# A change to a kernel

A Trainium2 kernel in raw Bass. Each change is traced through the code before it is run; then its result is given, and at the end why.

## The inputs

From the reference program:

~~~python
D_MODEL = 1024
BATCH = 1
SEQ = 1024
DEPTH = 2
DEC_BATCH = 8
DEC_SEQ = 1
PAST_LEN = 2048
PAGE_SIZE = 128
N_MIXERS = 2
N_MLA_LAYERS = (DEPTH + N_MIXERS - 1) // N_MIXERS
N_SWA_LAYERS = DEPTH // N_MIXERS
NORM_EPS = 1e-6
NEG_INF = -1e30
MLA_HEADS = 16
Q_LORA = 512
KV_LORA = 256
QK_NOPE = 128
QK_ROPE = 64
V_HEAD = 128
ROPE_THETA = 10000.0
MLA_QBLOCK = 128
MLA_WIDTH = MLA_HEADS * V_HEAD
MLA_IN = Q_LORA + KV_LORA + QK_ROPE + MLA_WIDTH
MLA_SCALE = 1.0 / math.sqrt(QK_NOPE + QK_ROPE)
SWA_HEADS = 16
SWA_KV_HEADS = 4
SWA_GROUP = SWA_HEADS // SWA_KV_HEADS
SWA_HEAD_DIM = 64
WINDOW = 128
SWA_Q = SWA_HEADS * SWA_HEAD_DIM
SWA_KV = SWA_KV_HEADS * SWA_HEAD_DIM
SWA_IN = 2 * SWA_Q + 2 * SWA_KV
SWA_SCALE = 1.0 / math.sqrt(SWA_HEAD_DIM)
kernel_name = 'hybrid_mla_swa_sink_decoder_step'
_drawn_inputs = setup_inputs
def setup_inputs(seed: int = 0) -> dict:
    key = jax.random.key(seed)
    ks = jax.random.split(key, 24)
    n_pages = PAST_LEN // PAGE_SIZE
    n_used = DEC_BATCH * n_pages
    n_phys = (5 * n_used + 3) // 4
    swa_buf = min(WINDOW, PAST_LEN)
    def nrm(k, shape, scale=1.0):
        return jax.random.normal(k, shape, jnp.float32) * scale
    def gain(k, shape):
        return 1.0 + 0.05 * jax.random.normal(k, shape, jnp.float32)
    perm = jax.random.permutation(ks[0], n_phys)
    page_table = perm[:n_used].reshape(DEC_BATCH, n_pages).astype(jnp.int32)
    return {
        'x_prompt': nrm(ks[1], (BATCH, SEQ, D_MODEL)),
        'x_sample': nrm(ks[2], (DEC_BATCH, DEC_SEQ, D_MODEL)),
        'cache_ckv': nrm(ks[3], (N_MLA_LAYERS, n_phys, PAGE_SIZE, KV_LORA)),
        'cache_kpe': nrm(ks[4], (N_MLA_LAYERS, n_phys, PAGE_SIZE, QK_ROPE)),
        'state_swa_k': nrm(ks[5], (N_SWA_LAYERS, DEC_BATCH, swa_buf, SWA_KV_HEADS, SWA_HEAD_DIM)),
        'state_swa_v': nrm(ks[6], (N_SWA_LAYERS, DEC_BATCH, swa_buf, SWA_KV_HEADS, SWA_HEAD_DIM)),
        'page_table': page_table,
        'pre_norm': gain(ks[7], (DEPTH, D_MODEL)),
        'post_norm': gain(ks[8], (DEPTH, D_MODEL)),
        'mla_w_in': nrm(ks[9], (N_MLA_LAYERS, D_MODEL, MLA_IN), D_MODEL ** -0.5),
        'mla_q_norm': gain(ks[10], (N_MLA_LAYERS, Q_LORA)),
        'mla_w_qb': nrm(ks[11], (N_MLA_LAYERS, Q_LORA, MLA_HEADS, QK_NOPE + QK_ROPE), Q_LORA ** -0.5),
        'mla_kv_norm': gain(ks[12], (N_MLA_LAYERS, KV_LORA)),
        'mla_w_uk': nrm(ks[13], (N_MLA_LAYERS, KV_LORA, MLA_HEADS, QK_NOPE), KV_LORA ** -0.5),
        'mla_w_uv': nrm(ks[14], (N_MLA_LAYERS, KV_LORA, MLA_HEADS, V_HEAD), KV_LORA ** -0.5),
        'mla_w_o': nrm(ks[15], (N_MLA_LAYERS, MLA_WIDTH, D_MODEL), MLA_WIDTH ** -0.5),
        'swa_w_in': nrm(ks[16], (N_SWA_LAYERS, D_MODEL, SWA_IN), D_MODEL ** -0.5),
        'swa_sinks': nrm(ks[17], (N_SWA_LAYERS, SWA_HEADS)),
        'swa_w_o': nrm(ks[18], (N_SWA_LAYERS, SWA_Q, D_MODEL), SWA_Q ** -0.5),
    }
def setup_inputs(seed=0):
    import zlib
    import numpy as np
    out = dict(_drawn_inputs(seed))
    spreads = {}
    factors = {}
    for name, (base, spread) in spreads.items():
        noise = np.random.default_rng([zlib.crc32(name.encode()), seed]).standard_normal(out[name].shape)
        drawn = base * np.exp(spread * noise) if base else spread * noise
        out[name] = __import__('jax').numpy.asarray(drawn.astype(out[name].dtype))
    for name, factor in factors.items():
        out[name] = (out[name] * factor).astype(out[name].dtype)
    return out
~~~

## The kernel

This version passes the check below. Parts that the changes do not touch are left out, as marked.

~~~python
from contextlib import ExitStack
import concourse.bass as bass
from concourse import mybir
P = 128
D = 1024
SEQ, DEC = 1024, 8
TOK = SEQ + DEC
NT = SEQ // P
KT = D // P
CH = TOK // 3
H = 16
QL, KVL, ROPE, NOPE = 512, 256, 64, 128
PAST, PAGE = 2048, 128
NPG = PAST // PAGE
# ... lines 15 to 19 left out
PGW = KVL + ROPE
# ... lines 21 to 26 left out
R32 = mybir.dt.float32r
# ... lines 28 to 31 left out
ds = bass.ds
def ge(eng, sem, value):
    if not isinstance(value, int) or value > 0:
        eng.wait_ge(sem, value)
def pairs(eng, n, body):
    body(0)
    if n > 1:
        with eng.Fori(1, n) as i:
            body(i)
# ... lines 41 to 69 left out
def job_matmuls(nc, w, slot, ps, bank, xh, xl, k0, start, stop):
    for k in range(KT):
        first, last = start and k == 0, stop and k == KT - 1
# ... lines 73 to 82 left out
def phase_mla_in(nc, a, g):
    ps = g.ps
    with ExitStack() as st:
        def sb(name, shape, dt=F32):
            return st.enter_context(nc.sbuf_tensor(name, shape, dt))
        def sem(name):
            return st.enter_context(nc.semaphore(name))
# ... lines 90 to 98 left out
        stat = sb("a_stat", [P, 2, 3])
        consts_in, consts_made = sem("a_consts_in"), sem("a_consts_made")
        x_in = [sem(f"a_x_in{u}") for u in range(2)]
        squared, rooted, inverted, scaled = sem("a_squared"), sem("a_rooted"), sem("a_inverted"), sem("a_scaled")
# ... lines 103 to 142 left out
        def _(act):
# ... lines 144 to 191 left out
            for c in range(6):
                ge(act, ss_done, c + 1)
                width = QL if c < 3 else KVL
# ... lines 195 to 332 left out
N_PT = sum(m + 1 for m in range(GRP))
N_BEFORE = [sum(k + 1 for k in range(m)) for m in range(GRP)]
def pt_bank(m, c):
    return 4 + (N_BEFORE[m] + c) % 2
def phase_mla_heads(nc, a, g):
    ps = g.ps
    with ExitStack() as st:
        def sb(name, shape, dt=F32):
            return st.enter_context(nc.sbuf_tensor(name, shape, dt))
        def sem(name):
            return st.enter_context(nc.semaphore(name))
# ... lines 344 to 351 left out
        prob = sb("b_prob", [P, 2, SEQ])
        pth, ptl = sb("b_pth", [P, NT * 2 * P], R32), sb("b_ptl", [P, NT * 2 * P], R32)
        ov, oh, ol = sb("b_ov", [P, 2, 2 * P]), sb("b_oh", [P, 2, 2 * P], R32), sb("b_ol", [P, 2, 2 * P], R32)
        stat = sb("b_stat", [P, 2, 4])
# ... lines 356 to 363 left out
        scored, maxed, exped, inverted, normed = (sem("b_scored"), sem("b_maxed"), sem("b_exped"),
                                                  sem("b_inverted"), sem("b_normed"))
        turned, pt_hi, pt_lo = sem("b_turned"), sem("b_pt_hi"), sem("b_pt_lo")
        mixed, gated, o_hi, o_lo = sem("b_mixed"), sem("b_gated"), sem("b_o_hi"), sem("b_o_lo")
# ... lines 368 to 388 left out
        def _(sp):
# ... lines 390 to 398 left out
            def body(i):
                for u in range(2):
                    load_gate(2 * i + u, u)
                    load(2 * i + u + 2)
# ... lines 403 to 407 left out
        def _(pool):
# ... lines 409 to 416 left out
            def cut_output(h, m):
# ... lines 418 to 420 left out
                nc.gpsimd.tensor_tensor(oh[:, v, :], ov[:, v, :], g.ones[:, 0:1].to_broadcast([P, 2 * P]),
                                        ALU.mult).then_inc(o_hi, 1)
# ... lines 423 to 443 left out
        def _(act):
            ge(act, mask_in, 16)
            nc.scalar.activation(maskr[:], mask[:], ACT.Copy).then_inc(mask_ok, 1)
            def project(h, u, j):
                what, c = PJ[j]
                n = N_PJ * h + j
                cols = slice(c * CH, (c + 1) * CH)
                if what == "qn":
                    ge(act, pj_done, n + 1)
                    if c == 2:
                        nc.scalar.activation(g.qs_nope[:, ds(h, 1), :].rearrange("p a n -> p (a n)"),
                                             ps[:, 7, CH - DEC:CH], ACT.Copy, scale=MLA_SCALE).then_inc(kept, 1)
                    nc.scalar.activation(qh[:, u, cols], ps[:, 7, 0:CH], ACT.Copy, scale=MLA_SCALE).then_inc(pj_hi, 1)
                elif what == "qr":
                    ge(act, pj_rot, 3 * h + c + 1)
                    nc.scalar.activation(qr[0:ROPE, u, cols], rot[:, 2, :], ACT.Copy, scale=MLA_SCALE).then_inc(pj_hi, 1)
                    if c == 2:
                        nc.scalar.activation(g.qs_rope[:, ds(h, 1), :].rearrange("p a n -> p (a n)"),
                                             rot[:, 2, CH - DEC:CH], ACT.Copy, scale=MLA_SCALE).then_inc(kept, 1)
# ... lines 463 to 466 left out
            def attend(h, u, what, m):
                if what == "score":
# ... lines 469 to 471 left out
                    nc.scalar.activation(prob[:, r, 0:keys],
                                         ps[:, 2 * r:2 * r + 2, :].rearrange("p b n -> p (b n)")[:, 0:keys],
                                         ACT.Exp, bias=stat[:, r, 0:1], accum_out=stat[:, r, 1:2]).then_inc(exped, 1)
                elif what == "turn":
                    ge(act, mixed, GRP * h + m)
                    for c in range(m + 1):
                        cols, n = (512 if c < m else 384), N_PT * h + N_BEFORE[m] + c
                        ge(act, turned, n + 1)
                        nc.scalar.activation(pth[:, c * 512:c * 512 + cols], ps[:, pt_bank(m, c), 0:cols], ACT.Copy).then_inc(pt_hi, 1)
            for j in range(N_PJ):
                project(0, 0, j)
            def body(i):
                for u in range(2):
                    h = 2 * i + u
                    head_steps(lambda what, m: attend(h, u, what, m), lambda j: project(h + 1, 1 - u, j))
            pairs(act, H // 2, body)
        @block.vector
        def _(dve):
            def project(h, u, j):
                what, c = PJ[j]
                n = N_PJ * h + j
                cols = slice(c * CH, (c + 1) * CH)
# ... lines 494 to 498 left out
                elif what == "qr":
                    ge(dve, pj_done, n + 1)
                    ge(dve, kept, 2 * h)
                    nc.vector.tensor_tensor(rot[:, 0, :], ps[0:ROPE, 7, 0:CH], g.cs[0:ROPE, cols], ALU.mult).then_inc(pj_mul, 1)
                    nc.vector.tensor_tensor(rot[:, 1, :], ps[ROPE:P, 7, 0:CH], g.cs[ROPE:P, cols], ALU.mult).then_inc(pj_mul, 1)
# ... lines 504 to 514 left out
            def norm(h, m):
                n, r, keys = Q_TILES * h + m, m % 2, (m + 1) * P
                ge(dve, exped, n + 1)
                nc.vector.reciprocal(stat[:, r, 2:3], stat[:, r, 1:2]).then_inc(inverted, 1)
                ge(dve, inverted, n + 1)
                nc.vector.tensor_scalar(prob[:, r, 0:keys], prob[:, r, 0:keys], stat[:, r, 2:3], None,
                                        ALU.mult).then_inc(normed, 1)
            def attend(i, u, what, m):
                h = 2 * i + u
                if what == "score":
                    n, r, keys = Q_TILES * h + m, m % 2, (m + 1) * P
                    ge(dve, scored, n + 1)
                    nc.vector.tensor_reduce(stat[:, r, 0:1],
                                            ps[:, 2 * r:2 * r + 2, :].rearrange("p b n -> p (b n)")[:, 0:keys],
                                            AX.X, ALU.max, negate=True).then_inc(maxed, 1)
# ... lines 530 to 532 left out
                elif what == "turn":
                    for c in range(m + 1):
                        cols, n = (512 if c < m else 384), N_PT * h + N_BEFORE[m] + c
# ... lines 536 to 539 left out
                else:
# ... lines 541 to 544 left out
                    nc.vector.tensor_tensor(ov[:, m % 2, :], ps[:, 6, 0:2 * P], gate[:, u, m * 2 * P:(m + 1) * 2 * P],
                                            ALU.mult).then_inc(gated, 1)
            for j in range(N_PJ):
                project(0, 0, j)
            def body(i):
                for u in range(2):
                    h = 2 * i + u
                    head_steps(lambda what, m: attend(i, u, what, m), lambda j: project(h + 1, 1 - u, j))
            pairs(dve, H // 2, body)
        @block.tensor
        def _(pe):
            def project(h, u, j):
# ... lines 557 to 573 left out
                else:
                    for t in range(4):
                        for k in range(2):
                            o = QW + 2 * P + k * P
                            cols = slice((4 * c + t) * P, (4 * c + t + 1) * P)
# ... lines 579 to 582 left out
            def attend(h, u, what, m):
# ... lines 584 to 601 left out
                elif what == "turn":
                    ge(pe, normed, Q_TILES * h + 2 * m + 2)
                    for c in range(m + 1):
                        n, bank = N_PT * h + N_BEFORE[m] + c, pt_bank(m, c)
                        ge(pe, pt_lo, n - 1)
                        for b in range(2):
                            for q in range(2):
# ... lines 609 to 611 left out
                                mm = nc.tensor.transpose(ps[:, bank, col:col + P],
                                                         prob[:, q, (2 * c + b) * P:(2 * c + b + 1) * P], g.ident[:])
                        mm.then_inc(turned, 1)
                else:
# ... lines 616 to 618 left out
                        ge(pe, pj_ready, N_PJ * (h + 1))
                    for k in range(2 * m + 2):
                        wide = 2 * P if k < 2 * m + 1 else P
                        col, v = k * 2 * P, slice(k * P, (k + 1) * P)
                        for x, (vt, pt) in enumerate(((vh, pth), (vh, ptl), (vl, pth))):
                            mm = nc.tensor.matmul(ps[:, 6, 2 * P - wide:2 * P], vt[:, u, v], pt[:, col:col + wide],
                                                  start=k == 0 and x == 0, stop=k == 2 * m + 1 and x == 2)
                    mm.then_inc(mixed, 1)
            ge(pe, mask_ok, 1)
            for j in range(N_PJ):
                project(0, 0, j)
            def body(i):
                for u in range(2):
# ... lines 632 to 637 stand in the diff
    with ExitStack() as st:
        def sb(name, shape, dt=F32):
# ... lines 640 to 710 stand in the diff
            ge(act, q_made, 1)
            for c in range(2):
                nc.scalar.activation(q_lat[:, c].rearrange("p b h -> p h b"),
                                     ps[:, 0, c * P:(c + 1) * P].rearrange("p (h b) -> p h b", b=DEC),
# ... lines 715 to 721 stand in the diff
                nc.scalar.activation(q_b[0:ROPE, u, 2, :], q_rot[:, ds(b, 1), :].rearrange("p a h -> p (a h)"),
                                     ACT.Copy).then_inc(b_copied, 1)
                nc.scalar.activation(k_b[:, u, 0:2], g.ckv_s[:, 0:2, ds(b, 1)].rearrange("p c a -> p (c a)"),
                                     ACT.Copy).then_inc(b_copied, 1)
                nc.scalar.activation(k_b[0:ROPE, u, 2:3], g.ckv_s[0:ROPE, 2, ds(b, 1)], ACT.Copy).then_inc(b_copied, 1)
                for c in range(4):
                    n, v = 4 * b + c, c % 2
# ... lines 729 to 751 stand in the diff
                    ge(dve, s_done, 5 * b + c - 1 if c > 1 else 5 * b - 3 + c)
# ... lines 753 to 805 stand in the diff
                    ge(pe, t_lat, n + 1)
                    ge(pe, t_rot, n + 1)
                    ge(pe, s_read, 5 * b + c)
                    if c == 0:
                        ge(pe, b_copied, 4 * (b + 1))
                    nc.tensor.matmul(ps[r, 6, :], q_b[:, u, 0, :], turned[:, v, 0, :], start=True, stop=False)
                    nc.tensor.matmul(ps[r, 6, :], q_b[:, u, 1, :], turned[:, v, 1, :], start=False, stop=False)
                    nc.tensor.matmul(ps[r, 6, :], q_b[0:ROPE, u, 2, :], turned[0:ROPE, v, 2, :], start=False,
                                     stop=True).then_inc(s_done, 1)
                turn(0)
                turn(1)
                score(0)
                turn(2)
                score(1)
# ... lines 820 to 857 stand in the diff
        w = Weights(nc, st, tag)
        read = st.enter_context(nc.semaphore(f"{tag}_read"))
        block = st.enter_context(nc.Block())
        @block.sync
        def _(sp):
            load_weights(nc, sp, w, a["w_tiles"], base, KT * halves)
        @block.gpsimd
        def _(pool):
            split_weights(nc, pool, w, g.ones, KT * halves)
        @block.scalar
        def _(act):
            def body(i):
                for u in range(2):
                    ge(act, w.used, halves * (2 * i + u + 1))
                    nc.scalar.activation(g.mt[:, ds(2 * i + u, 1), :].rearrange("p a (c n) -> p (a c) n", c=3),
                                         psum3(ps, u), ACT.Copy).then_inc(read, 1)
            pairs(act, KT // 2, body)
        @block.tensor
        def _(pe):
            def body(i):
                for u in range(2):
                    j = 2 * i + u
                    ge(pe, read, j - 1)
                    for s in range(halves):
                        slot = s if halves == 2 else u
                        ge(pe, w.split, halves * j + s + 1)
                        job_matmuls(nc, w, slot, ps, 3 * u, xh, xl, s * KT, s == 0, s == halves - 1).then_inc(w.used, 1)
            pairs(pe, KT // 2, body)
def phase_norms(nc, a, g, layer):
    ps, tag = g.ps, f"n{layer}"
    more = layer == 0
    with ExitStack() as st:
        def sb(name, shape, dt=F32):
            return st.enter_context(nc.sbuf_tensor(f"{tag}_{name}", shape, dt))
        def sem(name):
            return st.enter_context(nc.semaphore(f"{tag}_{name}"))
# ... lines 894 to 896 left out
        stat, stat2 = sb("stat", [P, 2, 3]), sb("stat2", [P, 2, 3])
        post_in, negated = sem("post_in"), sem("negated")
        res_in = [sem(f"res_in{u}") for u in range(2)]
        turned, squared, rooted, inverted, normed, summed = (sem("turned"), sem("squared"), sem("rooted"),
                                                             sem("inverted"), sem("normed"), sem("summed"))
# ... lines 902 to 927 left out
        if more:
            @block.gpsimd
            def _(pool):
                def body(i, u, rows):
                    t = 2 * i + u
                    ge(pool, x_hi, t + 1)
                    nc.gpsimd.tensor_tensor(g.xl[:, :, ds(t * P, rows)],
                                            x_g[:, u, :].rearrange("p (k n) -> p k n", k=KT)[:, :, 0:rows],
                                            g.xh[:, :, ds(t * P, rows)].bitcast(F32), ALU.subtract).then_inc(x_lo, 1)
                tiles(pool, body)
        @block.scalar
        def _(act):
# ... lines 940 to 947 left out
            def body(i, u, rows):
                t = 2 * i + u
                ge(act, turned, t + 1)
                nc.scalar.activation(junk[0:rows, :].rearrange("p (b n) -> p b n", b=2), ps[0:rows, 2 * u:2 * u + 2, :],
                                     ACT.Square, accum_out=stat[0:rows, u, 0:1]).then_inc(squared, 1)
                ge(act, squared, t + 1)
                ge(act, inverted, t - 1)
                nc.scalar.activation(stat[0:rows, u, 1:2], stat[0:rows, u, 0:1], ACT.Sqrt, scale=1.0 / D,
                                     bias=g.eps[0:rows]).then_inc(rooted, 1)
                store(i, u, rows)
                if more:
                    nc.scalar.activation(junk[0:rows], h1[0:rows, u, :], ACT.Square,
                                         accum_out=stat2[0:rows, u, 0:1]).then_inc(squared2, 1)
                    ge(act, squared2, t + 1)
                    ge(act, inverted2, t - 1)
                    nc.scalar.activation(stat2[0:rows, u, 1:2], stat2[0:rows, u, 0:1], ACT.Sqrt, scale=1.0 / D,
                                         bias=g.eps[0:rows]).then_inc(rooted2, 1)
                    ge(act, gained, t + 1)
                    nc.scalar.activation(g.xh[:, :, ds(t * P, rows)],
                                         x_g[:, u, :].rearrange("p (k n) -> p k n", k=KT)[:, :, 0:rows],
                                         ACT.Copy).then_inc(x_hi, 1)
# ... lines 969 to 972 left out
        def _(dve):
            ge(dve, post_in, 32 if more else 16)
            if more:
                nc.vector.tensor_scalar(g.nsinks[:], g.sinks[:], -1.0, None, ALU.mult).then_inc(negated, 1)
            def body(i, u, rows):
                t = 2 * i + u
                ge(dve, rooted, t + 1)
                nc.vector.reciprocal(stat[0:rows, u, 2:3], stat[0:rows, u, 1:2]).then_inc(inverted, 1)
                ge(dve, inverted, t + 1)
                nc.vector.scalar_tensor_tensor(out=y[0:rows, u, :].rearrange("p (b n) -> p b n", b=2),
                                               in0=ps[0:rows, 2 * u:2 * u + 2, :], scalar=stat[0:rows, u, 2:3],
                                               in1=post[0:rows].rearrange("p (b n) -> p b n", b=2),
                                               op0=ALU.mult, op1=ALU.mult).then_inc(normed, 1)
                ge(dve, normed, t + 1)
                ge(dve, res_in[u], 16 * (i + 1))
                ge(dve, stored[u], 16 * i)
                nc.vector.tensor_tensor(h1[0:rows, u, :], y[0:rows, u, :], res[0:rows, u, :], ALU.add).then_inc(summed, 1)
                if more:
                    ge(dve, rooted2, t + 1)
                    nc.vector.reciprocal(stat2[0:rows, u, 2:3], stat2[0:rows, u, 1:2]).then_inc(inverted2, 1)
                    ge(dve, inverted2, t + 1)
                    ge(dve, turned2, t - 1)
                    nc.vector.tensor_scalar(x_s[0:rows, u, :], h1[0:rows, u, :], stat2[0:rows, u, 2:3], None,
                                            ALU.mult).then_inc(scaled, 1)
                    ge(dve, turned2, t + 1)
                    ge(dve, x_lo, t - 1)
                    nc.vector.tensor_tensor(x_g[:, u, :].rearrange("p (k n) -> p k n", k=KT)[:, :, 0:rows],
                                            ps[:, 4 + 2 * u:6 + 2 * u, :].rearrange("p b (k n) -> p (b k) n", k=4)[:, :, 0:rows],
                                            g.gains[:, KT:2 * KT].unsqueeze(2).to_broadcast([P, KT, rows]),
                                            ALU.mult).then_inc(gained, 1)
# ... lines 1003 to 1024 left out
def phase_swa_in(nc, a, g):
    ps = g.ps
    NQ = 8
    with ExitStack() as st:
        def sb(name, shape, dt=F32):
            return st.enter_context(nc.sbuf_tensor(name, shape, dt))
        def sem(name):
            return st.enter_context(nc.semaphore(name))
# ... lines 1033 to 1035 left out
        hi, read, kept, zeroed = sem("f_hi"), sem("f_read"), sem("f_kept"), sem("f_zeroed")
# ... lines 1037 to 1047 left out
        def _(act):
            def query(i):
                for u in range(2):
# ... lines 1051 to 1053 left out
                    nc.scalar.activation(g.q_s[:, ds(j, 1), :].rearrange("p a n -> p (a n)"),
                                         ps[:, 3 * u + 2, CH - DEC:CH], ACT.Copy, scale=SWA_SCALE).then_inc(kept, 1)
                    nc.scalar.activation(chunks(q_h[:, u, :]), psum3(ps, u), ACT.Copy, scale=SWA_SCALE).then_inc(hi, 1)
# ... lines 1057 to 1115 left out
def phase_swa_attention(nc, a, g):
    ps = g.ps
# ... lines 1118 to 1120 left out
    with ExitStack() as st:
        def sb(name, shape, dt=F32):
            return st.enter_context(nc.sbuf_tensor(name, shape, dt))
        def sem(name):
            return st.enter_context(nc.semaphore(name))
# ... lines 1126 to 1130 left out
        prob = sb("s_prob", [P, 2, D])
# ... lines 1132 to 1134 left out
        stat = sb("s_stat", [P, 2, 4, 4])
# ... lines 1136 to 1141 left out
        scored, maxed, sunk, exped = sem("s_scored"), sem("s_maxed"), sem("s_sunk"), sem("s_exped")
        summed, inverted, normed = sem("s_summed"), sem("s_inverted"), sem("s_normed")
        turned, pt_hi, pt_lo, mixed, gated = (sem("s_turned"), sem("s_pt_hi"), sem("s_pt_lo"), sem("s_mixed"), sem("s_gated"))
# ... lines 1145 to 1228 left out
        def _(dve):
# ... lines 1230 to 1243 left out
            def tail(r, n):
                gp, ab, half = UNITS[n]
                unit, v, b = NU * r + n, n % 2, ab * 64
                ge(dve, pt_hi, unit + 1)
                nc.vector.tensor_tensor(ptl[:].rearrange("p (b n) -> p b n", b=2), ps[:, 4:6, :],
                                        pth[:].rearrange("p (b n) -> p b n", b=2).bitcast(F32), ALU.subtract).then_inc(pt_lo, 1)
                ge(dve, mixed, unit + 1)
                if ab == 0 and half == 0:
                    ge(dve, y_lo, 2 * r + gp - 1)
                nc.vector.tensor_tensor(ov[b:b + 64, gp, half * 512:(half + 1) * 512], ps[b:b + 64, 6 + v, :],
                                        gate[b:b + 64, gp, half * 512:(half + 1) * 512], ALU.mult).then_inc(gated, 1)
# ... lines 1255 to 1279 left out
        def _(pe):
# ... lines 1281 to 1316 left out
            def turn_and_mix(r, n):
# ... lines 1318 to 1334 left out
                mm.then_inc(mixed, 1)
# ... lines 1336 to 1342 left out
def phase_swa_samples(nc, a, g):
    ps = g.ps
    with ExitStack() as st:
        def sb(name, shape, dt=F32):
            return st.enter_context(nc.sbuf_tensor(name, shape, dt))
        def sem(name):
            return st.enter_context(nc.semaphore(name))
        ks, vs = sb("t_ks", [P, DEC, 256]), sb("t_vs", [P, DEC, 256])
        kst = sb("t_kst", [P, DEC, 2, P])
        sc_t, sc, pt = sb("t_sc_t", [P, P]), sb("t_sc", [P, P]), sb("t_pt", [P, P])
        bias = sb("t_bias", [P, P])
        sink = sb("t_sink", [P, 1])
        stat = sb("t_stat", [P, 6])
# ... lines 1356 to 1359 left out
        chain, exped, p_turned, p_copied, mixed, gated, y_hi, y_lo = (sem(n) for n in (
# ... lines 1361 to 1376 left out
        def _(act):
# ... lines 1378 to 1387 left out
            nc.scalar.activation(stat[:, 2:3], stat[:, 0:1], ACT.Exp, bias=sink[:]).then_inc(exped, 1)
            ge(act, p_turned, 1)
            nc.scalar.activation(pt[:], ps[:, 6, 0:P], ACT.Copy).then_inc(p_copied, 1)
            ge(act, gated, 2)
            nc.scalar.activation(g.xh[:, :, SEQ:TOK], ov[:], ACT.Copy).then_inc(y_hi, 1)
        @block.vector
        def _(dve):
# ... lines 1395 to 1398 left out
            nc.vector.tensor_reduce(stat[:, 5:6], sc[:], AX.X, ALU.max, negate=True).then_inc(chain, 1)
            ge(dve, chain, 1)
            nc.vector.tensor_scalar(stat[:, 4:5], sink[:], -1.0, None, ALU.mult).then_inc(biased, 1)
            ge(dve, biased, 2)
            nc.vector.tensor_tensor(stat[:, 0:1], stat[:, 5:6], stat[:, 4:5], ALU.min).then_inc(chain, 1)
            ge(dve, exped, 1)
            nc.vector.tensor_tensor(stat[:, 1:2], stat[:, 1:2], stat[:, 2:3], ALU.add).then_inc(chain, 1)
            ge(dve, chain, 3)
            nc.vector.reciprocal(stat[:, 3:4], stat[:, 1:2]).then_inc(chain, 1)
            ge(dve, chain, 4)
            nc.vector.tensor_scalar(sc[:], sc[:], stat[:, 3:4], None, ALU.mult).then_inc(chain, 1)
            ge(dve, mixed, 1)
            for ab in range(2):
                r = slice(ab * 64, ab * 64 + 64)
                nc.vector.tensor_tensor(ov[r], ps[r, 7, 0:P].rearrange("p (b q e) -> p q b e", b=DEC, e=2)[:, :, :, ab],
                                        g.sgate_s[r], ALU.mult).then_inc(gated, 1)
            ge(dve, y_hi, 1)
            nc.vector.tensor_tensor(g.xl[:, :, SEQ:TOK], ov[:], g.xh[:, :, SEQ:TOK].bitcast(F32), ALU.subtract).then_inc(y_lo, 1)
        @block.tensor
        def _(pe):
# ... lines 1419 to 1433 left out
            pe.drain().then_inc(scored, 1)
            ge(pe, s_copied, 2)
            nc.tensor.transpose(ps[:, 0, 0:P], sc_t[:], g.ident[:]).then_inc(s_turned, 1)
            ge(pe, chain, 5)
            nc.tensor.transpose(ps[:, 6, 0:P], sc[:], g.ident[:]).then_inc(p_turned, 1)
# ... lines 1439 to 1444 left out
            mm.then_inc(mixed, 1)
# ... lines 1446 to 1452 left out
def program(nc, a):
    g = Globals()
    with ExitStack() as ctx:
        g.o_out = [ctx.enter_context(nc.semaphore(f"o_out{u}")) for u in range(2)]
        g.xo_in = ctx.enter_context(nc.semaphore("xo_in"))
        first_sem = min(nc.free_semaphores)
        def sb(st, name, shape, dt=F32):
            return st.enter_context(nc.sbuf_tensor(name, shape, dt))
        def scratch(name, shape, dt=F32):
            return nc.dram_tensor(name, shape, dt, kind="Internal").ap()
        g.ps = ctx.enter_context(nc.psum_tensor("ps", [P, 8, 512], F32))
        g.gate_dram = scratch("gate_scratch", [H, P, SEQ])
        g.oh_dram, g.ol_dram = scratch("oh_scratch", [H, P, SEQ]), scratch("ol_scratch", [H, P, SEQ])
        g.h1_dram = scratch("h1_scratch", [TOK, D])
# ... lines 1467 to 1469 left out
        g.ident, g.identr, g.ones = sb(ctx, "ident", [P, P]), sb(ctx, "identr", [P, P], R32), sb(ctx, "ones", [P, P])
        g.eps = sb(ctx, "eps", [P, 1])
        g.gains = sb(ctx, "gains", [P, 22])
        with ExitStack() as layer:
            g.gate_s = sb(layer, "gate_s", [P, H, DEC])
            g.qs_nope = sb(layer, "qs_nope", [P, H + 1, DEC])
            g.qs_rope = sb(layer, "qs_rope", [ROPE, H + 1, DEC])
            g.ckv_s = sb(layer, "ckv_s", [P, 3, DEC])
            with ExitStack() as st:
                g.cs = sb(st, "cs", [P, TOK])
                over = nc.sbuf_base
                g.cqh, g.cql = sb(st, "cqh", [P, 4, TOK], R32), sb(st, "cql", [P, 4, TOK], R32)
                g.cq_alias = nc.alloc_sbuf_tensor_at("cq_alias", [P, 8 * TOK], F32, offset=over)
                g.ckvh, g.ckvl = sb(st, "ckvh", [P, 2, SEQ], R32), sb(st, "ckvl", [P, 2, SEQ], R32)
                g.krh = sb(st, "krh", [P, SEQ], R32)
                g.krl = sb(st, "krl", [ROPE, SEQ], R32)
                phase_mla_in(nc, a, g)
# ... lines 1487 to 1494 stand in the diff
            g.k_h, g.k_l = sb(layer, "k_h", [P, 2, P + SEQ], R32), sb(layer, "k_l", [P, 2, P + SEQ], R32)
            g.kT, g.vT = sb(layer, "kT", [P, 2, TOK]), sb(layer, "vT", [P, 2, TOK])
            g.q_s, g.sgate_s = sb(layer, "q_s", [P, 8, DEC]), sb(layer, "sgate_s", [P, 8, DEC])
            g.sinks, g.nsinks = sb(layer, "sinks", [P, H]), sb(layer, "nsinks", [P, H])
            g.xh, g.xl = sb(layer, "xh", [P, KT, TOK], R32), sb(layer, "xl", [P, KT, TOK], R32)
            phase_norms(nc, a, g, 0)
            phase_swa_in(nc, a, g)
            phase_swa_attention(nc, a, g)
            phase_swa_samples(nc, a, g)
            phase_out(nc, a, g, "h", B_SO, g.xh, g.xl, 1)
            phase_norms(nc, a, g, 1)
_OUTS = [("y_prompt", (1, SEQ, D)), ("y_sample", (DEC, 1, D)), ("new_ckv_prompt", (1, 1, SEQ, KVL)),
         ("new_kpe_prompt", (1, 1, SEQ, ROPE)), ("new_ckv_sample", (1, DEC, 1, KVL)),
         ("new_kpe_sample", (1, DEC, 1, ROPE)), ("new_swa_k_prompt", (1, 1, P, 4, 64)),
         ("new_swa_v_prompt", (1, 1, P, 4, 64)), ("new_swa_k_sample", (1, DEC, P, 4, 64)),
         ("new_swa_v_sample", (1, DEC, P, 4, 64))]
def layouts(np, x):
    def tiles(w):
        rows, cols = w.shape
        return w.reshape(rows // D, KT, P, cols // P, P).transpose(3, 0, 2, 1, 4).reshape(-1, P, D)
# ... lines 1515 to 1521 left out
    cols = (heads[:, None] * 64 + np.arange(64)[None, :]).reshape(-1)
# ... lines 1523 to 1575 left out
~~~

## The check

Each version is built for the chip and then run in the instruction-level simulator with its race detector on. The run must end, and the outputs must be finite and agree with the reference within bounds. A version can fail by a data race, a semaphore race, a deadlock, NaN or inf, wrong values, a read of memory that it has not written, or a refusal by the build. The simulator fills memory that was never written with NaN and refuses most reads of bytes that still belong to an earlier tile. The race detector takes semaphore waits and drains, with what follows from them, as order. Queue order serves between TensorE's matmuls and transposes, except in the row-tile case below; on another engine it does not order a compute instruction's write after an earlier compute instruction's read, whatever the distance. It also counts as data races, when nothing orders them, two engines on one PSUM bank and 32-partition quadrant, reads included; two matmuls from different row tiles of one tiling mode into one bank and quadrant; and two Pool instructions in which different Q7 cores both read or both write the same 16 partitions, the cores being counted from each operand's start partition. A wait on an engine's compute instruction covers its earlier compute instructions. Most reads of SBUF or PSUM bytes last written under another tensor's name are refused, padding included.

## Change 1, to the kernel above

~~~diff
--- before.py
+++ after.py
@@ -632,6 +632,8 @@
                     h = 2 * i + u
                     head_steps(lambda what, m: attend(h, u, what, m), lambda j: project(h + 1, 1 - u, j))
             pairs(pe, H // 2, body)
+SLOTS = 4
+SELF = (NPG + 1) * H
 def phase_mla_samples(nc, a, g):
     ps = g.ps
     SW = PAST + 1
@@ -640,71 +642,69 @@
             return st.enter_context(nc.sbuf_tensor(name, shape, dt))
         def sem(name):
             return st.enter_context(nc.semaphore(name))
+        xo_l = g.xo_l
+        pages = sb("c_pages", [P, SLOTS, NPG, PGW])
         table = sb("c_table", [1, DEC * NPG], I32)
-        pages = sb("c_pages", [P, 2, NPG, PGW])
         turned = sb("c_turned", [P, 2, 3, 512])
         prob = sb("c_prob", [48, SW + 3])
         pt = sb("c_pt", [P, (NPG + 1) * H])
-        wk = sb("c_wk", [P, 2, KVL])
+        wk = sb("c_wk", [P, H, KVL])
         q_lat = sb("c_q_lat", [P, 2, DEC, H])
         q_rot = sb("c_q_rot", [ROPE, DEC, H])
         q_b, k_b = sb("c_q_b", [P, 2, 3, H]), sb("c_k_b", [P, 2, 3])
-        o_lat = sb("c_o_lat", [P, DEC, 2, H])
+        o_rows = sb("c_o_rows", [48, DEC // 2, KVL])
+        o_lat = sb("c_o_lat", [P, DEC // 2, 2, 3, H])
         o_s = sb("c_o_s", [P, H, DEC])
         stat = sb("c_stat", [48, 4])
-        new_row = sb("c_new_row", [1, 2, KVL])
+        new_row = sb("c_new_row", [1, SLOTS, KVL])
         table_in, xo_in = sem("c_table_in"), g.xo_in
-        page_in = [sem(f"c_page_in{u}") for u in range(2)]
-        wk_in = [sem(f"c_wk_in{u}") for u in range(2)]
-        wk_used = sem("c_wk_used")
+        page_in = [sem(f"c_page_in{s}") for s in range(SLOTS)]
+        wk_in = sem("c_wk_in")
+        cleared, rows_turned, lat_kept = sem("c_cleared"), sem("c_rows_turned"), sem("c_lat_kept")
         q_made, q_kept = sem("c_q_made"), sem("c_q_kept")
         b_copied = sem("c_b_copied")
         t_done, t_lat, t_rot = sem("c_t_done"), sem("c_t_lat"), sem("c_t_rot")
         s_done, s_read = sem("c_s_done"), sem("c_s_read")
-        maxed, exped, inverted, normed = sem("c_maxed"), sem("c_exped"), sem("c_inverted"), sem("c_normed")
+        maxed, exped, inverted = sem("c_maxed"), sem("c_exped"), sem("c_inverted")
         p_turned, p_copied, mixed, o_kept, tail_begun = (sem("c_p_turned"), sem("c_p_copied"), sem("c_mixed"),
                                                        sem("c_o_kept"), sem("c_tail_begun"))
         out_made, out_gated, out_hi, out_lo = sem("c_out_made"), sem("c_out_gated"), sem("c_out_hi"), sem("c_out_lo")
         block = st.enter_context(nc.Block())
         def order(eng, lead, tail):
-            lead(0, 0, 0)
-            def body(i):
-                lead(i, 2 * i + 1, 1)
-                tail(i, 2 * i, 0)
-                lead(i + 1, 2 * i + 2, 0)
-                tail(i, 2 * i + 1, 1)
-            pairs(eng, DEC // 2 - 1, body)
-            last = DEC // 2 - 1
-            lead(last, DEC - 1, 1)
-            tail(last, DEC - 2, 0)
-            tail(last, DEC - 1, 1)
+            def body(j):
+                lead(j, SLOTS * j, 0)
+                for s in range(1, SLOTS):
+                    lead(j, SLOTS * j + s, s)
+                    tail(j, SLOTS * j + s - 1, s - 1)
+                tail(j, SLOTS * j + SLOTS - 1, SLOTS - 1)
+            pairs(eng, DEC // SLOTS, body)
         @block.sync
         def _(sp):
             nc.sync.dma_start(table[:], a["page_table"].rearrange("(o b) n -> o (b n)", o=1)).then_inc(table_in, 16)
-            def load_wk(name, n, h):
-                ge(sp, wk_used, n - 1)
-                nc.sync.dma_start(wk[:, n % 2, :], a[name][h]).then_inc(wk_in[n % 2], 16)
-            for h in range(H):
-                load_wk("w_uk_turned", h, h)
+            nc.sync.dma_start(wk[:], a["w_uk_turned"].rearrange("h p k -> p h k")).then_inc(wk_in, 16)
             ge(sp, table_in, 16)
-            def load_pages(b, u):
-                ge(sp, mixed, b - 1)
-                nc.sync.dma_start(new_row[:, u, :], a["new_ckv_sample"][0, ds(b, 1), 0, :]).then_inc(page_in[u], 16)
+            def load_pages(b, s):
+                ge(sp, mixed, b - SLOTS + 1)
+                nc.sync.dma_start(new_row[:, s, :], a["new_ckv_sample"][0, ds(b, 1), 0, :]).then_inc(page_in[s], 16)
                 for n in range(NPG):
                     page = nc.sync.value_load(table[0:1, ds(b * NPG + n, 1)], min_val=0,
                                               max_val=a["cache_ckv"].shape[1] - 1)
-                    nc.sync.dma_start(pages[:, u, n, 0:KVL], a["cache_ckv"][0, ds(page, 1)].rearrange("a p c -> (a p) c")
-                                      ).then_inc(page_in[u], 16)
-                    nc.sync.dma_start(pages[:, u, n, KVL:PGW], a["cache_kpe"][0, ds(page, 1)].rearrange("a p c -> (a p) c")
-                                      ).then_inc(page_in[u], 16)
-            pairs(sp, DEC // 2, lambda i: [load_pages(2 * i + u, u) for u in range(2)])
-            for h in range(H):
-                load_wk("w_uv_heads", H + h, h)
+                    nc.sync.dma_start(pages[:, s, n, 0:KVL], a["cache_ckv"][0, ds(page, 1)].rearrange("a p c -> (a p) c")
+                                      ).then_inc(page_in[s], 16)
+                    nc.sync.dma_start(pages[:, s, n, KVL:PGW], a["cache_kpe"][0, ds(page, 1)].rearrange("a p c -> (a p) c")
+                                      ).then_inc(page_in[s], 16)
+            pairs(sp, DEC // SLOTS, lambda j: [load_pages(SLOTS * j + s, s) for s in range(SLOTS)])
+            ge(sp, q_made, 1)
+            nc.sync.dma_start(wk[:], a["w_uv_heads"].rearrange("h p k -> p h k")).then_inc(wk_in, 16)
         @block.gpsimd
         def _(pool):
+            nc.gpsimd.memset(o_rows[:], 0.0).then_inc(cleared, 1)
+            ge(pool, page_in[SLOTS - 1], 16 * (2 * NPG + 1))
             for h in range(H):
                 nc.gpsimd.dma_start(g.xo_h[:, h, 0:SEQ].bitcast(F32), g.oh_dram[h]).then_inc(xo_in, 16)
-                nc.gpsimd.dma_start(g.xo_l[:, h, 0:SEQ].bitcast(F32), g.ol_dram[h]).then_inc(xo_in, 16)
+            for h in range(H):
+                ge(pool, mixed, DEC - SLOTS + 1 + ((h + 1) * TOK - 1) // (NPG * PGW))
+                nc.gpsimd.dma_start(xo_l[:, h, 0:SEQ].bitcast(F32), g.ol_dram[h]).then_inc(xo_in, 16)
             ge(pool, xo_in, 16 * 2 * H)
         @block.scalar
         def _(act):
@@ -715,7 +715,8 @@
                                      ACT.Copy).then_inc(q_kept, 1)
             nc.scalar.activation(q_rot[:].rearrange("p b h -> p h b"), g.qs_rope[:, 0:H, :], ACT.Copy).then_inc(q_kept, 1)
             ge(act, q_kept, 3)
-            def lead(i, b, u):
+            def lead(j, b, s):
+                u = s % 2
                 ge(act, s_done, 5 * (b - 1))
                 nc.scalar.activation(q_b[:, u, 0:2, :], q_lat[:, :, ds(b, 1), :].rearrange("p c a h -> p c (a h)"),
                                      ACT.Copy).then_inc(b_copied, 1)
@@ -729,23 +730,35 @@
                     ge(act, t_done, n + 1)
                     ge(act, s_done, 5 * b + c - 1 if c > 1 else 5 * b - 3 + c)
                     nc.scalar.activation(turned[:, v, 0:2, :], ps[:, 3 * v:3 * v + 2, :], ACT.Copy).then_inc(t_lat, 1)
-            def tail(i, b, u):
+                    if c == 1 and s > 0:
+                        softmax(b - 1, 1 - u)
+            def softmax(b, u):
                 r = slice(32 * u, 32 * u + H)
                 ge(act, maxed, b + 1)
                 nc.scalar.activation(prob[r, 0:SW], prob[r, 0:SW], ACT.Exp, bias=stat[r, 0:1],
                                      accum_out=stat[r, 1:2]).then_inc(exped, 1)
+            def tail(j, b, s):
+                r = slice(32 * (s % 2), 32 * (s % 2) + H)
+                if s == SLOTS - 1:
+                    softmax(b, s % 2)
                 ge(act, p_turned, b + 1)
-                nc.scalar.activation(pt[:, 0:NPG * H], ps[:, 7, H:(NPG + 1) * H], ACT.Copy).then_inc(p_copied, 1)
-                nc.scalar.activation(pt[0:1, NPG * H:], ps[0:1, 7, (NPG + 1) * H:(NPG + 2) * H], ACT.Copy).then_inc(p_copied, 1)
+                nc.scalar.activation(pt[:, 0:NPG * H], ps[:, 7, 0:NPG * H], ACT.Copy).then_inc(p_copied, 1)
+                nc.scalar.activation(pt[0:1, NPG * H:], ps[0:1, 7, NPG * H:(NPG + 1) * H], ACT.Copy).then_inc(p_copied, 1)
+                ge(act, cleared, 1)
+                ge(act, inverted, b + 1)
                 ge(act, mixed, b + 1)
-                nc.scalar.activation(o_lat[:, ds(b, 1), :, :].rearrange("p a c h -> p (a c h)"),
-                                     ps[:, 7, 0:2 * H], ACT.Copy).then_inc(o_kept, 1)
+                nc.scalar.activation(o_rows[r, ds(SLOTS // 2 * j + s // 2, 1), :].rearrange("p a k -> p (a k)"),
+                                     ps[r, 7, KVL:2 * KVL], ACT.Copy, scale=stat[r, 2:3]).then_inc(o_kept, 1)
             order(act, lead, tail)
+            ge(act, rows_turned, 1)
+            nc.scalar.activation(o_lat[:].rearrange("p i c v h -> p (i c v h)"), ps[:, 1, 0:DEC * 48],
+                                 ACT.Copy).then_inc(lat_kept, 1)
             ge(act, out_gated, 1)
             nc.scalar.activation(g.xo_h[:, :, SEQ:TOK], o_s[:], ACT.Copy).then_inc(out_hi, 1)
         @block.vector
         def _(dve):
-            def lead(i, b, u):
+            def lead(j, b, s):
+                u = s % 2
                 for c in range(4):
                     n, v = 4 * b + c, c % 2
                     ge(dve, t_done, n + 1)
@@ -753,53 +766,64 @@
                     nc.vector.tensor_copy(turned[0:ROPE, v, 2, :], ps[0:ROPE, 3 * v + 2, :]).then_inc(t_rot, 1)
                     if c > 0:
                         scores(b, u, c - 1)
+                    if c == 0 and s > 0:
+                        greatest(b - 1, 1 - u)
+                    if c == 2 and s > 0:
+                        invert(b - 1, 1 - u)
                 scores(b, u, 3)
                 ge(dve, s_done, 5 * b + 5)
-                nc.vector.tensor_copy(prob[32 * u:32 * u + H, PAST:SW], ps[32 * u:32 * u + H, 7, 0:1]).then_inc(s_read, 1)
+                nc.vector.tensor_copy(prob[32 * u:32 * u + H, PAST:SW], ps[32 * u:32 * u + H, 7, SELF:SELF + 1]).then_inc(s_read, 1)
             def scores(b, u, c):
                 ge(dve, s_done, 5 * b + c + 1)
                 if c == 0:
                     ge(dve, p_turned, b - 1)
                 nc.vector.tensor_copy(prob[32 * u:32 * u + H, c * 512:(c + 1) * 512],
                                       ps[32 * u:32 * u + H, 6, :]).then_inc(s_read, 1)
-            def tail(i, b, u):
+            def greatest(b, u):
                 r = slice(32 * u, 32 * u + H)
                 ge(dve, s_read, 5 * (b + 1))
+                ge(dve, exped, b - 1)
                 nc.vector.tensor_reduce(stat[r, 0:1], prob[r, 0:SW], AX.X, ALU.max, negate=True).then_inc(maxed, 1)
+            def invert(b, u):
+                r = slice(32 * u, 32 * u + H)
                 ge(dve, exped, b + 1)
+                ge(dve, o_kept, b - 1)
                 nc.vector.reciprocal(stat[r, 2:3], stat[r, 1:2]).then_inc(inverted, 1)
-                ge(dve, inverted, b + 1)
-                nc.vector.tensor_scalar(prob[r, 0:SW], prob[r, 0:SW], stat[r, 2:3], None, ALU.mult).then_inc(normed, 1)
+            def tail(j, b, s):
+                if s == SLOTS - 1:
+                    greatest(b, s % 2)
+                    invert(b, s % 2)
             order(dve, lead, tail)
             ge(dve, out_made, 1)
             nc.vector.tensor_tensor(o_s[:], ps[:, 0, 0:P].rearrange("p (h b) -> p h b", b=DEC), g.gate_s[:],
                                     ALU.mult).then_inc(out_gated, 1)
             ge(dve, out_hi, 1)
-            nc.vector.tensor_tensor(g.xo_l[:, :, SEQ:TOK], o_s[:], g.xo_h[:, :, SEQ:TOK].bitcast(F32),
+            ge(dve, mixed, DEC)
+            nc.vector.tensor_tensor(xo_l[:, :, SEQ:TOK], o_s[:], g.xo_h[:, :, SEQ:TOK].bitcast(F32),
                                     ALU.subtract).then_inc(out_lo, 1)
         @block.tensor
         def _(pe):
+            ge(pe, wk_in, 16)
             for h in range(H):
-                ge(pe, wk_in[h % 2], 16 * (h // 2 + 1))
                 for c in range(2):
-                    mm = nc.tensor.matmul(ps[:, 0, c * P + h * DEC:c * P + (h + 1) * DEC], wk[:, h % 2, c * P:(c + 1) * P],
+                    mm = nc.tensor.matmul(ps[:, 0, c * P + h * DEC:c * P + (h + 1) * DEC], wk[:, h, c * P:(c + 1) * P],
                                           g.qs_nope[:, h, :], start=True, stop=True)
-                mm.then_inc(wk_used, 1)
-            pe.drain().then_inc(q_made, 1)
+            mm.then_inc(q_made, 1)
             ge(pe, q_kept, 3)
-            def lead(i, b, u):
+            def lead(j, b, s):
+                u = s % 2
                 r = slice(32 * u, 32 * u + H)
                 def turn(c):
                     n, v = 4 * b + c, c % 2
                     ge(pe, t_lat, n - 1)
                     ge(pe, t_rot, n - 1)
                     if c == 0:
-                        ge(pe, page_in[u], 16 * (2 * NPG + 1) * (i + 1))
+                        ge(pe, page_in[s], 16 * (2 * NPG + 1) * (j + 1))
                     for k in range(4):
                         for f in range(3):
                             width = P if f < 2 else ROPE
                             mm = nc.tensor.transpose(ps[0:width, 3 * v + f, k * P:(k + 1) * P],
-                                                     pages[:, u, 4 * c + k, f * P:f * P + width], g.ident[:])
+                                                     pages[:, s, 4 * c + k, f * P:f * P + width], g.ident[:])
                     mm.then_inc(t_done, 1)
                 def score(c):
                     n, v = 4 * b + c, c % 2
@@ -820,38 +844,40 @@
                 turn(3)
                 score(2)
                 score(3)
-                ge(pe, o_kept, b - 1)
-                nc.tensor.matmul(ps[r, 7, 0:1], q_b[:, u, 0, :], k_b[:, u, 0:1], start=True, stop=False)
-                nc.tensor.matmul(ps[r, 7, 0:1], q_b[:, u, 1, :], k_b[:, u, 1:2], start=False, stop=False)
-                nc.tensor.matmul(ps[r, 7, 0:1], q_b[0:ROPE, u, 2, :], k_b[0:ROPE, u, 2:3], start=False,
+                ge(pe, o_kept, b - 1 if s else b)
+                nc.tensor.matmul(ps[r, 7, SELF:SELF + 1], q_b[:, u, 0, :], k_b[:, u, 0:1], start=True, stop=False)
+                nc.tensor.matmul(ps[r, 7, SELF:SELF + 1], q_b[:, u, 1, :], k_b[:, u, 1:2], start=False, stop=False)
+                nc.tensor.matmul(ps[r, 7, SELF:SELF + 1], q_b[0:ROPE, u, 2, :], k_b[0:ROPE, u, 2:3], start=False,
                                  stop=True).then_inc(s_done, 1)
-            def tail(i, b, u):
-                r = slice(32 * u, 32 * u + H)
-                ge(pe, normed, b + 1)
+            def tail(j, b, s):
+                r = slice(32 * (s % 2), 32 * (s % 2) + H)
+                ge(pe, exped, b + 1)
+                ge(pe, o_kept, b)
+                ge(pe, s_read, 5 * (b + 2) if s < SLOTS - 1 else 5 * (b + 1))
                 pe.sem_inc(tail_begun, 1)
                 for n in range(NPG):
-                    nc.tensor.transpose(ps[:, 7, (n + 1) * H:(n + 2) * H], prob[r, n * PAGE:(n + 1) * PAGE], g.ident[r, r])
-                nc.tensor.transpose(ps[0:1, 7, (NPG + 1) * H:(NPG + 2) * H], prob[r, PAST:SW],
-                                    g.ident[r, r]).then_inc(p_turned, 1)
+                    nc.tensor.transpose(ps[:, 7, n * H:(n + 1) * H], prob[r, n * PAGE:(n + 1) * PAGE], g.ident[r, r])
+                nc.tensor.transpose(ps[0:1, 7, NPG * H:(NPG + 1) * H], prob[r, PAST:SW], g.ident[r, r]).then_inc(p_turned, 1)
                 ge(pe, p_copied, 2 * (b + 1))
-                for c in range(2):
-                    cols = slice(c * P, (c + 1) * P)
-                    for n in range(NPG):
-                        nc.tensor.matmul(ps[:, 7, c * H:(c + 1) * H], pages[:, u, n, cols], pt[:, n * H:(n + 1) * H],
-                                         start=n == 0, stop=False)
-                    mm = nc.tensor.matmul(ps[:, 7, c * H:(c + 1) * H], new_row[:, u, cols], pt[0:1, NPG * H:],
-                                          start=False, stop=True)
-                mm.then_inc(mixed, 1)
+                for n in range(NPG):
+                    nc.tensor.matmul(ps[r, 7, KVL:2 * KVL], pt[:, n * H:(n + 1) * H], pages[:, s, n, 0:KVL],
+                                     start=n == 0, stop=False)
+                nc.tensor.matmul(ps[r, 7, KVL:2 * KVL], pt[0:1, NPG * H:], new_row[:, s, :], start=False,
+                                 stop=True).then_inc(mixed, 1)
             order(pe, lead, tail)
             ge(pe, o_kept, DEC)
+            for i in range(DEC // 2):
+                for c in range(2):
+                    n = 2 * i + c
+                    mm = nc.tensor.transpose(ps[:, 1, n * 48:(n + 1) * 48], o_rows[:, i, c * P:(c + 1) * P], g.ident[0:48, 0:48])
+            mm.then_inc(rows_turned, 1)
+            ge(pe, lat_kept, 1)
+            ge(pe, wk_in, 32)
             for h in range(H):
-                n = H + h
-                ge(pe, wk_in[n % 2], 16 * (n // 2 + 1))
                 for c in range(2):
-                    mm = nc.tensor.matmul(ps[:, 0, h * DEC:(h + 1) * DEC], wk[:, n % 2, c * P:(c + 1) * P],
-                                          o_lat[:, :, c, h], start=c == 0, stop=c == 1)
-                mm.then_inc(wk_used, 1)
-            pe.drain().then_inc(out_made, 1)
+                    mm = nc.tensor.matmul(ps[:, 0, h * DEC:(h + 1) * DEC], wk[:, h, c * P:(c + 1) * P],
+                                          o_lat[:, :, c, 0:3:2, h], start=c == 0, stop=c == 1)
+            mm.then_inc(out_made, 1)
 def phase_out(nc, a, g, tag, base, xh, xl, halves):
     ps = g.ps
     with ExitStack() as st:
@@ -1487,8 +1513,10 @@
                 phase_mla_heads(nc, a, g)
             g.mt = nc.alloc_sbuf_tensor_at("mt", [P, KT, TOK], F32, offset=(nc.sbuf_usable_end - KT * TOK * 4) // 64 * 64)
             with ExitStack() as st:
-                g.xo_h, g.xo_l = sb(st, "xo_h", [P, H, TOK], R32), sb(st, "xo_l", [P, H, TOK], R32)
+                g.xo_h = sb(st, "xo_h", [P, H, TOK], R32)
+                g.xo_l = nc.alloc_sbuf_tensor_at("xo_l", [P, H, TOK], R32, offset=nc.sbuf_base)
                 phase_mla_samples(nc, a, g)
+                sb(st, "xo_l_room", [P, H, TOK])
                 phase_out(nc, a, g, "d", B_MO, g.xo_h, g.xo_l, 2)
         clear_semaphores(nc, first_sem)
         with ExitStack() as layer:
~~~

### Trace

1. Hunks in order.
- Constants: `SLOTS = 4`, `SELF = 272`.
- Buffers: `pages` becomes first, [P,4,16,320]; `wk` holds all 16 heads; `o_rows` [48,4,256] is new; `o_lat` is [P,4,2,3,16]. `wk_used` and `normed` are removed; `cleared`, `rows_turned`, `lat_kept` are new. `order` runs two groups of four samples.
- SP: one DMA per `wk` fill; pages wait `mixed >= b-3`.
- Pool: memset of `o_rows`; `xo_l` loads wait on `mixed`.
- ACT: softmax moves into `lead`; scaled copy from bank 7 columns 256:512 to `o_rows`; bank 1 to `o_lat`.
- DVE: `greatest` and `invert` move into `lead`; self score is read at column 272.
- PE: new tail waits, mix with `pt` stationary, transposes into bank 1.
- Program: `xo_l` is placed at `nc.sbuf_base`, over the phase's buffers.

2. What does `xo_l` overlay? It spans 16·1032·4 = 66048 bytes. `pages` spans 4·5120·4 = 81920 bytes and is allocated first, so the overlay stays inside `pages`. A slot is 20480 bytes. Pool waits `mixed >= 5 + ((h+1)·1032-1)//5120`.
- h=3: last element 4127, slot 0, needs 5 (sample 4 mixed).
- h=4: 5159, slot 1, needs 6.
- h=14: 15479, slot 3, needs 8; h=15 needs 8.

Sample 4+s is the last reader of slot s, and its page DMAs precede its turns through `page_in`. DVE's write of `xo_l[:, :, SEQ:TOK]` follows `ge(dve, mixed, DEC)`. `phase_out` reads all of `xo_l` after it was written under that name. Whether the base of `pages` equals `nc.sbuf_base` exactly is not printed.

3. Space: `xo_h` 66048, `pages` 81920, `turned` 12288, `prob` 8208, `pt` 1088, `wk` 16384, `q_lat` 1024, `q_rot` 512, `q_b`/`k_b` 408, `o_rows` 4096, `o_lat` 1536, `o_s` 512, `table` 512, `new_row` 4096, `stat` 16. The sum is 198648, plus about 3300 of printed outer tensors, near 202000 against about 212992 (the Trainium skill, "SBUF — State Buffer", gives roughly 208 KiB usable). `g.mt` starts near 179968 and so overlaps the later sample buffers; it is written in `phase_out`, a later block. During `phase_out`, `xo_l_room` restores the earlier layout.

4. `wk`: the second fill follows `ge(sp, q_made, 1)`, which rides on the last q matmul, and matmuls finish in order. PE waits 16, then 32. The two DMAs never fly together. Page reuse: b=4 waits `mixed >= 1`, b=7 waits 4, each the mix of b-4.

5. Deadlock, s>0 (b=1). PE order: turn0, turn1, score0, turn2, score1, turn3, score2, score3, self, tail(0).
- DVE: copy c0, `greatest(0)` needing its own `s_read >= 5`, copy c1, scores(0), copy c2, scores(1), `invert(0)` needing `exped >= 1`.
- ACT: copy c0, copy c1 (needs `s_done >= 5b-2`, earlier), `softmax(0)` needing `maxed >= 1`, available after turn0.
- PE tail(0) needs `s_read >= 10`, given at the end of DVE lead(1), which needs only PE's self score.

For s=3: PE tail(3) needs `exped >= 4`; ACT runs tail(2), then softmax(3); DVE runs `greatest(3)` at once. Lead(4): DVE `p_turned >= 3` and PE `o_kept >= 4` come from the earlier group. No cycle appears.

6. Bank 6: `score(c)` waits `s_read >= 5b+c`; counts per sample stay at five, so each write follows the previous copy.

7. Bank 7, the self score. PE writes `ps[r,7,272]` in quadrant u after `o_kept >= b-1` (s>0), which covers ACT's reads for tail(b-2); tail(b-1) comes later in PE order. For s=0, tail(b-1) came earlier and the wait is `o_kept >= b`. DVE's read of column 272 for b follows `s_done >= 5b+5`. The next PE write is tail(b-1), gated by `s_read >= 5(b+1)`, or for s=0 the self score of b+1, after score0's `s_read >= 5(b+1)`. For tail(3) the wait is 20. Could DVE's read overlap ACT's? ACT tail(b-1) follows `p_turned`, hence DVE's read; ACT tail(b-2) precedes the self matmul. Both sides are ordered.

8. Bank 7, the tail. Transposes write columns 0:272 after `o_kept >= b`. The mix writes `ps[r,7,256:512]` after `p_copied >= 2(b+1)`, so the overlap at 256:272 is already copied. `start=n == 0` overwrites all 256 columns; the self score at 272 was read before. ACT reads after `mixed`.

9. Row tiles on bank 7. Transposes of tail(b) use rows 0:16 or 32:48, and consecutive tails are separated by `o_kept >= b`. The self matmuls of b+1 precede them through `s_done` and `s_read`. The K=1 `new_row` matmul starts at partition 0, the same row position as the K=128 ones before it. In tail(3), `o_kept >= 3` again separates it.

10. `pt`: ACT's write for b+1 follows its own `ge(act, mixed, b+1)`. `prob[r]`: DVE's copy for b waits `p_turned >= b-1` (tail(b-2) transposes); the reduce precedes Exp by `maxed`; the transposes wait `exped`.

11. `stat`. Column 0: `greatest(b)` waits `exped >= b-1`, covering softmax(b-2). Column 2: `invert(b)` waits `o_kept >= b-1`, and ACT reads after `inverted >= b+1`. Column 1: softmax(b) overwrites what `invert(b-2)` read; ACT tail(b-2) waited `inverted >= b-1`. Is that tail before softmax(b)? softmax(b) sits in lead(b+1), after tail(b-1−1) in `order`; softmax(3) sits after tail(2); softmax(4) in lead(5) after tail(3). It is in every case.

12. `turned`, `q_b`, `k_b` keep their waits; q_b slot u waits `s_done >= 5(b-1)`, the end of lead(b-2).

13. `o_rows`: the memset covers 48 partitions, each core its own 16, so rows 16:32 are zero. ACT waits `cleared`. Index 2j + s//2: b=0→(0, rows 0), b=5→(2, rows 32), b=7→(3, rows 32). Each cell is written once. The scale pointer and operands all start at partition 0 or 32.

14. Final stage. Eight transposes fill bank 1 columns 0:384 = `DEC*48`, after `o_kept >= 8`; the last ACT read of bank 1 as a turn bank precedes that increment. Column n·48 + v·16 + h matches (i c v h). `o_lat[:, :, c, 0:3:2, h]` yields (i, v∈{0,2}), sample order 2i, 2i+1, eight columns. Unnormalised probabilities times the reciprocal sum give the same value as before.

15. Semaphores: `page_in[3]` at 528 is waited by Pool and PE; the second round on slot 3 waits `mixed >= 4`. Pool's wait at 528 is not ordered before those later increments, but only sample 3's full set can first reach 528, since the second round follows PE's identical wait. `xo_in` has one wait at 512, the total.

16. Weighing. No certain fault appears. The riskiest access is the `xo_l` DMA over `pages`, closed by `ge(pool, mixed, DEC - SLOTS + 1 + ...)`; next is bank 7, closed by the `s_read` and `o_kept` waits. Residual risks are space near the top and unprinted placement. The forecast is a pass.

Verdict before the run: it passes the check (chance of passing: 66 in 100).

### Result

The version passed the check.

## Why change 1 passed

A near version read memory that it had not written, or went out of bounds:

~~~text
RuntimeError: Attempt to read data for sbuf tensor xo_l (id: 72) accessed memory that's potentially conflicting with
  - c_xo_l_4603 (line 647, 
~~~

From that version to this one:

~~~diff
--- before.py
+++ after.py
@@ -643,7 +643,6 @@
         def sem(name):
             return st.enter_context(nc.semaphore(name))
-        over = nc.sbuf_base
+        xo_l = g.xo_l
         pages = sb("c_pages", [P, SLOTS, NPG, PGW])
-        xo_l = nc.alloc_sbuf_tensor_at("c_xo_l", [P, H, TOK], R32, offset=over)
         table = sb("c_table", [1, DEC * NPG], I32)
         turned = sb("c_turned", [P, 2, 3, 512])
@@ -1516,6 +1515,7 @@
             with ExitStack() as st:
                 g.xo_h = sb(st, "xo_h", [P, H, TOK], R32)
+                g.xo_l = nc.alloc_sbuf_tensor_at("xo_l", [P, H, TOK], R32, offset=nc.sbuf_base)
                 phase_mla_samples(nc, a, g)
-                g.xo_l = sb(st, "xo_l", [P, H, TOK], R32)
+                sb(st, "xo_l_room", [P, H, TOK])
                 phase_out(nc, a, g, "d", B_MO, g.xo_h, g.xo_l, 2)
         clear_semaphores(nc, first_sem)
~~~

The most fragile place is the overlay of `xo_l` on `pages`. Two things keep it right: time and name.

Time: `xo_l` spans 66048 bytes from `nc.sbuf_base`, and `pages`, allocated first, spans 81920. Pool's `ge(pool, mixed, DEC - SLOTS + 1 + ((h + 1) * TOK - 1) // (NPG * PGW))` holds each load until the last reader of the slots it covers has finished (5 for h=3, 8 for h=14). DVE's write follows `ge(dve, mixed, DEC)`.

Name: the check refuses most reads of bytes last written under another tensor's name. This rule comes from the check and the message, not from a skill page. The near version wrote through `xo_l = nc.alloc_sbuf_tensor_at("c_xo_l", ...)`, then allocated `g.xo_l = sb(st, "xo_l", ...)` after the phase. The message names both: a read of `xo_l` conflicting with `c_xo_l_4603`. The reader is likely a matmul of `phase_out`; the message does not name it.

Here `xo_l = g.xo_l` makes writer and reader one tensor, and `sb(st, "xo_l_room", [P, H, TOK])` keeps `phase_out`'s buffers off those bytes. Before the change, `g.xo_l` was one ordinary tensor allocated ahead of both phases. Neither version was run on the chip.

The trace in hindsight. The forecast was right. Step 2 decided it: it checked the `mixed` thresholds and that `phase_out` reads `xo_l` written "under that name". Step 3's "The sum is 198648" recounts to the same figure. Step 2 left the base of `pages` open and step 3 counted only the printed outer tensors; the pass shows that the placement and the space served in the simulator. Step 15 argued Pool's wait at 528 on `page_in[3]` from PE's identical wait, which the second round follows; the detector accepted it.

To carry over. When a change overlays one SBUF tensor on another with `alloc_sbuf_tensor_at`, check that writer and later reader use the same tensor, and that each write waits for the last reader of the bytes it covers. Check also that the next phase reserves those bytes.
